# A change to a kernel

A Trainium2 kernel in Tile for eight cores. Each change is traced through the code before it is run; then its result is given, and at the end why.

## The inputs

From the reference program:

~~~python
D_MODEL = 1024
BATCH = 1
SEQ = 1024
DEPTH = 1
PLE_DIM = 256
CONV_HEADS = 8
CONV_HEAD_DIM = 64
CONV_WIDTH = CONV_HEADS * CONV_HEAD_DIM
CONV_K = 3
MLA_HEADS = 8
Q_LORA = 256
KV_LORA = 128
QK_NOPE = 64
QK_ROPE = 32
V_HEAD = 64
MLA_WIDTH = MLA_HEADS * V_HEAD
D_MIX = CONV_WIDTH + MLA_WIDTH
D_IN = 3 * CONV_WIDTH + Q_LORA + KV_LORA + QK_ROPE
D_FF = 2816
FFN_CONV_K = 3
Q_BLOCK = 128
ROPE_THETA = 10000.0
EPS = 1e-6
kernel_name = "hybrid_shortconv_mla_convffn_ple"
_first_inputs = setup_float32
_narrow_inputs = setup_float32
~~~

The reference program's inputs, by name, type and shape, before any split over the cores:

~~~text
x: bfloat16 [1, 1024, 1024]
p: bfloat16 [1, 1, 1024, 256]
norm_mix_g: bfloat16 [1, 1024]
w_in: bfloat16 [1, 1024, 1952]
conv_w: bfloat16 [1, 3, 512]
q_norm_g: bfloat16 [1, 256]
w_uq: bfloat16 [1, 256, 768]
kv_norm_g: bfloat16 [1, 128]
w_ukv: bfloat16 [1, 128, 1024]
w_o: bfloat16 [1, 1024, 1024]
norm_ffn_g: bfloat16 [1, 1024]
w_up: bfloat16 [1, 1024, 5632]
ffn_conv_w: bfloat16 [1, 3, 5632]
ffn_conv_b: bfloat16 [1, 5632]
w_down: bfloat16 [1, 2816, 1024]
ple_norm_g: bfloat16 [1, 1024]
w_ple_gate: bfloat16 [1, 1024, 1024]
w_ple_proj: bfloat16 [1, 256, 1024]
final_norm_g: bfloat16 [1024]
~~~

## The kernel

This version passes the check below. Parts that the changes do not touch are left out, as marked.

~~~python
import ml_dtypes
import numpy as np
import concourse.bass as bass
import concourse.tile as tile
from concourse import mybir
from concourse.libnrt import CoreAddress, get_dma_mask_from_physical, logical_to_physical_core_id
BF = mybir.dt.bfloat16
F32 = mybir.dt.float32
ALU = mybir.AluOpType
ACTF = mybir.ActivationFunctionType
AX = mybir.AxisListType
G8 = [list(range(8))]
D = 1024
T = 128
NH = 8
EPS = 1e-6
DFF = 2816
PW = DFF // 4
FW = 384
def input_shard_spec():
    sh = ("core_a", "core_b", "hbm")
    return {"p": (None, None, sh, None)}
def kernel(tc, ins, outs):
    nc = tc.nc
    out = outs[0]
    pid = nc.partition_id()
    E = mybir.EngineType
    par = pid % 2
# ... lines 29 to 47 left out
    with ExitStack() as es:
# ... lines 49 to 51 left out
        def after(i, j):
            tc.add_manual_dep(i.ins, j.ins.name, mybir.DependencyInfo(mybir.DependencyClass.Sync, mybir.DependencyReason.DATA),
                              reason="keep the DMA engines free for the exchange")
        nc.scalar.preload_act_table(ACTF.Exp)
        ident = cst.tile([128, 128], BF, name="ident")
        nc.scalar.dma_start(out=ident[:], in_=id_d[:, :])
        rows = cst.tile([8, 128], BF, name="rows")
        nc.scalar.dma_start(out=rows[0:8, :], in_=ins["norm_mix_g"][0].rearrange("(a b) -> a b", b=128))
        XH = act.tile([2, D], BF, name="XH", tag="fct", bufs=4)
        nc.scalar.dma_start(out=XH[0:1, :], in_=x[0, bass.ds((pid * T + 1023) % 1024, 1), :])
        nc.scalar.dma_start(out=XH[1:2, :], in_=x[0, bass.ds((pid * T + 128) % 1024, 1), :])
        wlat = wts.tile([128, 8, 416], BF, name="wlat")
        nc.sync.dma_start(out=wlat[:, 0:4, :], in_=w_in[:, 0:4, 1536:1952])
        X = act.tile([128, D], BF, name="X")
        nc.sync.dma_start(out=X[:], in_=x[0, bass.ds(pid * T, T), :])
        nc.sync.dma_start(out=wlat[:, 4:8, :], in_=w_in[:, 4:8, 1536:1952])
        wukv = wts.tile([128, 1024], BF, name="wukv")
        nc.sync.dma_start(out=wukv[:], in_=ins["w_ukv"][0])
        rows1 = cst.tile([16, 128], BF, name="rows1")
        tb = cst.tile([128, 64], F32, name="tb")
        nc.sync.dma_start(out=tb[:], in_=tbl_d[bass.ds(pid * T, T), :])
        wuq = wts.tile([128, 2, 768], BF, name="wuq")
# ... lines 74 to 77 left out
        hmk = cst.tile([128, 2], F32, name="hmk")
        late = []
        def big(nm):
            return wts.tile([128, 2048], BF, tag="big", bufs=16, name=nm)
        rows2 = cst.tile([16, 128], BF, name="rows2")
        frow = cst.tile([4, 2 * FW], BF, name="frow")
        emk = cst.tile([128, 2], F32, name="emk")
        P_t = act.tile([128, 256], BF, name="P_t")
# ... lines 86 to 94 left out
        def small():
            if smalls:
                o, i_ = smalls.pop(0)
                late.append(nc.sync.dma_start(out=o, in_=i_))
# ... lines 99 to 122 left out
        wup = wts.tile([128, 8, 2 * FW], BF, name="wup")
        w_up = ins["w_up"][0].rearrange("(kt k) n -> k kt n", k=128)
        for gu in range(2):
            late.append(nc.sync.dma_start(out=wup[:, :, 128 + 256 * gu:384 + 256 * gu], in_=w_up[:, :, bass.ds(win + gu * DFF + 64, 256)]))
        wpp = wts.tile([128, 2, D], BF, name="wpp")
        late.append(nc.sync.dma_start(out=wpp[:], in_=ins["w_ple_proj"][0].rearrange("(kt k) n -> k kt n", k=128)))
        wg = []
        late2, late3, late4, late5 = [], [], [], []
        w_gt = ins["w_ple_gate"][0].rearrange("(kt k) n -> k kt n", k=128)
        def w_gate(a, b):
            for i in range(a, b):
                v = big(f"wg{i}")[:].rearrange("k (kt n) -> k kt n", kt=2)
                (late, late, late4, late5)[i].append(nc.sync.dma_start(out=v, in_=w_gt[:, i * 2:(i + 1) * 2, :]))
                wg.extend([v[:, 0, :], v[:, 1, :]])
# ... lines 137 to 162 left out
        gfin = wts.tile([128, D], BF, name="gfin")
        late5.append(nc.sync.dma_start(out=gfin[:], in_=ins["final_norm_g"].rearrange("(o n) -> o n", o=1).broadcast_to([128, D])))
        mhalf = cst.tile([128, 2], F32, name="mhalf")
        nc.gpsimd.memset(mhalf[:], -0.5)
        def rstd_of(ms, n=128, nm="", add=None):
            r = act.tile([n, 1], F32, name="rstd" + nm)
            if add is not None:
                me = act.tile([n, 1], F32, name="mse" + nm)
                nc.gpsimd.tensor_scalar(out=me[:], in0=ms, scalar1=add, scalar2=None, op0=ALU.add)
                ms = me[:]
            nc.gpsimd.tensor_tensor(out=r[:], in0=ms, in1=mhalf[0:n, 0:1], op=ALU.pow)
            return r
        junk = act.tile([128, D], BF, name="junk")
        KH = [(0, 2), (2, 4), (4, 8)]
        kTh = [act.tile([98, 8, b - a, T], BF, name=f"kT{a}") for a, b in KH]
        kOf = [(i, h - a) for i, (a, b) in enumerate(KH) for h in range(a, b)]
        vA = act.tile([128, 8, 520], BF, name="vA")
        qT = act.tile([98, 8, T], BF, name="qT")
        yT = act.tile([128, 8, T], BF, name="yT")
        x2 = act.tile([128, D], F32, name="x2")
        wtmp = cst.tile([128, 1], F32, name="wtmp")
        pj = act.tile([128, D], F32, name="pj")
        ALL = {E.PE, E.DVE, E.Activation}
        SC = 96.0 ** -0.5
        zz = act.tile([128, 512], BF, name="zz", tag="pt", bufs=4)
        nc.gpsimd.memset(zz[:], 0.0)
        ones = act.tile([128, 128], F32, name="ones")
        nc.gpsimd.memset(ones[:], 1.0)
        kO = act.tile([98, 8, T], BF, name="kO", tag="kO")
        nc.gpsimd.memset(kO[96:98, :, :], 1.0)
        vO = act.tile([128, 8, 65], BF, name="vO")
        nc.gpsimd.memset(vO[:, :, 64:65], 1.0)
        kvs = ExitStack()
        cc = kvs.enter_context(tc.collective(replica_groups=G8, shared_outs=[k[:] for k in kTh] + [vA[:]], sems=4))
        wu8 = wukv[:].rearrange("l (h c) -> l h c", h=8)
        wq8 = wuq[:].rearrange("l k (h c) -> l k h c", h=8)
        with tc.psum_pool(name="ps1", bufs=1) as ps, tc.manual_schedule(engines=ALL | {E.Pool}):
            def tpose(dst, src, n=128):
                nc.tensor.transpose(dst, src, ident[0:n, 0:n])
            gv = cst.tile([128, 40], F32, name="gv")
            fcw = cst.tile([128, 6, 4], F32, name="fcw")
            vp = ps.tile([128, 40], BF, name="vp", tag="tp", bufs=2)
            lp = ps.tile([128, 512], F32, name="mm", bufs=5)
            cv0 = ps.tile([128, 3, 130], F32, name="cv")
            def spin(n, w=390):
                for _ in range(n):
                    nc.tensor.matmul(cv0[:].rearrange("a b c -> a (b c)")[:, 0:w], zz[:, 0:128], zz[:, 0:w], start=True, stop=True)
            spin(8)
            tpose(vp[:, 0:8], rows[0:8, :], 8)
            hT = act.tile([128, 8, 128], BF, name="hT", tag="H")
            hTn = act.tile([128, 8, 130], BF, name="hTn")
            hpA = ps.tile([128, 5, 128], BF, name="tp", bufs=2)
            hpB = ps.tile([128, 3, 128], BF, name="tp", bufs=2)
            ms = act.tile([128, 2], F32, name="ms")
# ... lines 217 to 220 left out
            msx = act.tile([128, 1], F32, name="msx")
# ... lines 222 to 230 left out
            def rstd_lat(m, nm):
                me = act.tile([128, 1], F32, name="mse" + nm)
                nc.gpsimd.tensor_scalar(out=me[:], in0=msx[:], scalar1=EPS, scalar2=m, op0=ALU.mult, op1=ALU.add)
                return rstd_of(me[:], nm=nm)
# ... lines 235 to 237 left out
            dgx = act.tile([128, 128], F32, name="dgx")
            nc.scalar.activation(dgx[:], ident[:], ACTF.Copy, scale=rs[:])
            lq = ps.tile([128, 512], F32, name="mm", bufs=5)
            for kt in range(8):
                nc.tensor.matmul(lq[:, 0:256], hT[:, kt, :], wlat[:, kt, 0:256], start=kt == 0, stop=kt == 7)
            rbp = ps.tile([128, 128], F32, name="mm", bufs=5)
            nc.tensor.matmul(rbp[:], ones[:], dgx[:], start=True, stop=True)
            rb = act.tile([128, 128], F32, name="rb")
            mk = act.tile([128, 1], F32, name="mk")
            nc.scalar.activation(junk[:, 0:128], lp[:, 256:384], ACTF.Square, scale=128.0 ** -0.5, accum_out=mk[:])
            rk = rstd_lat(mk[:], "k")
            mq = act.tile([128, 1], F32, name="mq")
# ... lines 250 to 252 left out
            vp = ps.tile([128, 40], BF, name="vp", tag="tp", bufs=2)
            tpose(vp[:, 0:15], rows1[0:15, :], 15)
            nc.scalar.copy(gv[:, 8:23], vp[:, 0:15])
            hhp = ps.tile([128, 8, 2], BF, name="hhp", tag="tp", bufs=2)
            for kt in range(8):
                tpose(hhp[:, kt, :], XH[:, kt * 128:(kt + 1) * 128], 2)
            tbr = cst.tile([128, 64], F32, name="tbr")
            nc.vector.tensor_scalar(out=tbr[:], in0=tb[:], scalar1=rs[:], scalar2=None, op0=ALU.mult)
            def rope(dst, src, h, nm, tb=tb):
                t1 = act.tile([128, h, 32], F32, name="rt1" + nm, tag="fct" if h == 8 else "rt1", bufs=4 if h == 8 else 1)
                t2 = act.tile([128, h, 32], F32, name="rt2" + nm, tag="fct" if h == 8 else "rt2", bufs=4 if h == 8 else 1)
                nc.vector.tensor_tensor(out=t1[:], in0=src, in1=tb[:, 0:32].unsqueeze(1).broadcast_to([128, h, 32]), op=ALU.mult)
                nc.vector.tensor_tensor(out=t2[:, :, 0:16], in0=src[:, :, 16:32],
                                        in1=tb[:, 32:48].unsqueeze(1).broadcast_to([128, h, 16]), op=ALU.mult)
                nc.vector.tensor_tensor(out=t2[:, :, 16:32], in0=src[:, :, 0:16],
                                        in1=tb[:, 48:64].unsqueeze(1).broadcast_to([128, h, 16]), op=ALU.mult)
                nc.vector.tensor_tensor(out=dst, in0=t1[:], in1=t2[:], op=ALU.add)
            krt = act.tile([128, 1, 32], BF, name="krt")
            rope(krt[:], lp[:, 384:416].rearrange("a (h b) -> a h b", h=1), 1, "k", tbr)
            spin(2)
            def hTn_(eng, a, b):
                eng.tensor_tensor(out=hTn[:, a:b, 1:129], in0=hT[:, a:b, :],
                                  in1=rb[:].unsqueeze(1).broadcast_to([128, b - a, 128]), op=ALU.mult)
            cN = act.tile([128, 128], BF, name="cN")
            nc.vector.tensor_scalar(out=cN[:], in0=lp[:, 256:384], scalar1=rk[:], scalar2=None, op0=ALU.mult)
            hsq = act.tile([128, 8, 2], F32, name="hsq")
            hht = act.tile([128, 8, 2], F32, name="hht")
            nc.vector.tensor_copy(hht[:], hhp[:])
            nc.vector.tensor_tensor(out=hsq[:], in0=hht[:], in1=hht[:], op=ALU.mult)
            nc.vector.tensor_tensor(out=hht[:], in0=hht[:], in1=gv[:, 0:8].unsqueeze(2).broadcast_to([128, 8, 2]), op=ALU.mult)
            cp = ps.tile([128, 128], BF, name="tp", bufs=2)
            tpose(cp[:], cN[:])
            ssp = ps.tile([128, 8, 2], F32, name="ssp", tag="tp", bufs=2)
            nc.tensor.matmul(ssp[:], ones[:], hsq[:], start=True, stop=True)
            hTn_(nc.vector, 0, 3)
            qN = act.tile([128, 256], BF, name="qN")
            nc.vector.tensor_scalar(out=qN[:], in0=lq[:, 0:256], scalar1=rq[:], scalar2=None, op0=ALU.mult)
            msh = act.tile([128, 2], F32, name="msh")
            nc.vector.tensor_reduce(out=msh[:], in_=ssp[:].rearrange("p k h -> p h k"), axis=AX.X, op=ALU.add)
            hTn_(nc.gpsimd, 5, 8)
            def conv_mm(j, i, dst):
                for kt in range(8):
                    nc.tensor.matmul(dst, wcv[j // 2][i][:, kt, (j % 2) * 128:(j % 2 + 1) * 128], hTn[:, kt, :], start=kt == 0, stop=kt == 7)
            xss = {}
            def conv_sb(j, ct, a=0, b=3):
                if a == 0:
                    xss[j] = act.tile([128, 3, 130], F32, name="xs", bufs=2)
                nc.scalar.copy(xss[j][:, a:b, :], ct)
            def conv_ops(j):
                xs = xss[j]
                u = act.tile([128, 130], F32, name="u", bufs=2)
                t = act.tile([128, 128], F32, name="cvt", bufs=2)
                t2 = [act.tile([128, 128], F32, name="cvt2", bufs=2) for _ in range(2)]
                def tap(k, dst):
                    return lambda: nc.gpsimd.tensor_scalar(out=dst[:], in0=u[:, k:k + 128], scalar1=gv[:, 11 + 4 * k + j:12 + 4 * k + j],
                                                           scalar2=None, op0=ALU.mult)
                def add(k):
                    return lambda: nc.gpsimd.tensor_tensor(out=t[:], in0=t[:], in1=t2[k][:], op=ALU.add)
                return [lambda: nc.gpsimd.tensor_tensor(out=u[:], in0=xs[:, 0, :], in1=xs[:, 1, :], op=ALU.mult),
                        tap(0, t), tap(1, t2[0]), tap(2, t2[1]), add(0), add(1),
                        lambda: nc.gpsimd.tensor_tensor(out=yT[:, j, :], in0=xs[:, 2, 1:129], in1=t[:], op=ALU.mult)]
            def conv_dve(j):
                xs = xss[j]
                u = act.tile([128, 130], F32, name="u", bufs=2)
                nc.vector.tensor_tensor(out=u[:], in0=xs[:, 0, :], in1=xs[:, 1, :], op=ALU.mult)
                t = act.tile([128, 128], F32, name="cvt", bufs=2)
                nc.vector.tensor_scalar(out=t[:], in0=u[:, 0:128], scalar1=gv[:, 11 + j:12 + j], scalar2=None, op0=ALU.mult)
                for k in (1, 2):
                    nc.vector.scalar_tensor_tensor(out=t[:], in0=u[:, k:k + 128], scalar=gv[:, 11 + 4 * k + j:12 + 4 * k + j], in1=t[:],
                                                   op0=ALU.mult, op1=ALU.add)
                nc.vector.tensor_tensor(out=yT[:, j, :], in0=xs[:, 2, 1:129], in1=t[:], op=ALU.mult)
            def ksend(i):
                a, b = KH[i]
                return cc.remote_dma_broadcast_einops(
                    kTh[i][:].rearrange("d r h t -> d r (h t)"), kO[:, a:b, :].rearrange("d h t -> d (h t)"),
                    remote_sem=cc.sems[i], repeat="R p f -> S p R f")
            kps = []
            for h0, h1 in ((0, 2), (2, 4)):
                kp = ps.tile([96, h1 - h0, 128], F32, name="mm", bufs=5)
                nc.tensor.matmul(kp[64:96], krt[:, 0, :], ident[:].unsqueeze(1).broadcast_to([128, h1 - h0, 128]), start=True, stop=True)
                kps.append(kp)
            cT = act.tile([128, 128], BF, name="cT")
            nc.scalar.activation(cT[:], cp[:], ACTF.Copy, scale=gv[:, 8:9])
            qp = ps.tile([128, 2, 128], BF, name="tp", bufs=2)
            qnT = act.tile([128, 2, 128], BF, name="qnT")
            for k in range(2):
                tpose(qp[:, k, :], qN[:, k * 128:(k + 1) * 128])
            nc.vector.tensor_tensor(out=qnT[:], in0=qp[:], in1=gv[:, 9:11].unsqueeze(2).broadcast_to([128, 2, 128]), op=ALU.mult)
            for i, h0 in enumerate((0, 2)):
                for h in (h0, h0 + 1):
                    nc.tensor.matmul(kps[i][0:64, h - h0, :], wu8[:, h, 0:64], cT[:], start=True, stop=True)
            nc.scalar.copy(kO[0:96, 0:2, :], kps[0][:])
            inc = [ksend(0)]
            nc.scalar.copy(kO[0:96, 2:4, :], kps[1][:])
            inc.append(ksend(1))
            rh = act.tile([128, 2], F32, name="rh")
            nc.gpsimd.tensor_scalar(out=rh[:], in0=msh[:], scalar1=1.0 / D, scalar2=EPS, op0=ALU.mult, op1=ALU.add)
            nc.gpsimd.tensor_tensor(out=rh[:], in0=rh[:], in1=mhalf[:], op=ALU.pow)
            nc.gpsimd.tensor_tensor(out=rh[:], in0=rh[:], in1=hmk[:], op=ALU.mult)
            hTn_(nc.vector, 3, 5)
            rp = ps.tile([128, 8, 32], F32, name="mm", bufs=5)
            for k in range(2):
                nc.tensor.matmul(rp[:], qnT[:, k, :], wq8[:, k, :, 64:96], start=k == 0, stop=k == 1)
            k4 = ps.tile([96, 4, 128], F32, name="mm", bufs=5)
            nc.tensor.matmul(k4[64:96], krt[:, 0, :], ident[:].unsqueeze(1).broadcast_to([128, 4, 128]), start=True, stop=True)
            for h in range(4, 8):
                nc.tensor.matmul(k4[0:64, h - 4, :], wu8[:, h, 0:64], cT[:], start=True, stop=True)
            vp2 = ps.tile([128, 512], F32, name="mm", bufs=5)
            nc.tensor.matmul(vp2[:], cT[:], wu8[:, :, 64:128], start=True, stop=True)
            nc.scalar.copy(kO[0:96, 4:8, :], k4[:])
            nc.scalar.copy(vO[:, :, 0:64], vp2[:].rearrange("t (h c) -> t h c", h=8))
            inc.append(ksend(2))
            trig = cc.last_trigger
            qrt = act.tile([128, 8, 32], BF, name="qrt")
            rope(qrt[:], rp[:], 8, "q")
            nc.vector.tensor_tensor(out=hTn[:, :, 0:130:129], in0=hht[:], in1=rh[:].unsqueeze(1).broadcast_to([128, 8, 2]), op=ALU.mult)
            qps = [ps.tile([96, 2, 128], F32, name="mm", bufs=5) for _ in range(4)]
            for h in range(8):
                for k in range(2):
                    nc.tensor.matmul(qps[h // 2][0:64, h % 2, :], wq8[:, k, h, 0:64], qnT[:, k, :], start=k == 0, stop=k == 1)
            for h in range(8):
                nc.tensor.matmul(qps[h // 2][64:96, h % 2, :], qrt[:, h, :], ident[:], start=True, stop=True)
            for i in range(4):
                (nc.vector.tensor_copy if i % 2 == 0 else nc.scalar.copy)(qT[0:96, 2 * i:2 * i + 2, :], qps[i][:])
            with kvs:
                incv = cc.remote_dma_broadcast_einops(vA[:], vO[:].rearrange("t h c -> t (h c)"),
                                                      remote_sem=cc.sems[3], repeat="R p f -> S p R f")
                for dm in late:
                    after(dm, trig)
                for i, n, dst in ((0, inc[0], kTh[0][:]), (1, inc[1], kTh[1][:]), (2, inc[2], kTh[2][:]), (3, incv, vA[:])):
                    cc.wait_inc(cc.sems[i], n, acquire=[dst])
        yM = act.tile([128, 8, 64], BF, name="yM")
        x1 = act.tile([128, D], F32, name="x1")
        x1b = act.tile([128, D], BF, name="H")
        m1 = act.tile([128, 4], F32, name="m1")
        hfO = act.tile([128, 8, T], BF, name="hfO", tag="kO")
        hfT = act.tile([128, 64 * T], BF, name="hfT")
        HC = [(0, 1), (1, 2), (2, 4), (4, 6), (6, 8)]
        hfA = [hfT[:, a * 8 * T:b * 8 * T].rearrange("p (r k t) -> p r k t", r=8, k=b - a) for a, b in HC]
        hfk = [hfA[i][:, :, kt - a, :] for i, (a, b) in enumerate(HC) for kt in range(a, b)]
        hfs = ExitStack()
        with tc.psum_pool(name="ps2", bufs=1, reuse_waits="tile") as ps, tc.manual_schedule(engines=ALL | {E.Pool}):
            nms, s1t, m3s, pts, os_ = {}, {}, {}, {}, {}
            def S(i):
                h, n = i // 2, i % 2
                s1 = s1t[i] = ps.tile([128, 512], F32, name="s1", bufs=3)
                nc.tensor.matmul(s1[:], qT[0:96, h, :], kTh[kOf[h][0]][0:96, n * 4:(n + 1) * 4, kOf[h][1], :], start=True, stop=True)
            def R(i):
                b, c = i // 4, i % 4
                if c == 0:
                    nms[b] = act.tile([128, 2, 2], F32, name="nm", bufs=2)
                nc.vector.tensor_reduce(out=nms[b][:, c // 2, c % 2:c % 2 + 1], in_=s1t[i][:], axis=AX.X, op=ALU.max, negate=True)
            def M(b):
                m3 = m3s[b] = act.tile([128, 2, 2], BF, name="m3", bufs=2)
                mm = act.tile([128, 2], F32, name="mmn", bufs=2)
                for e in range(2):
                    nc.gpsimd.tensor_scalar(out=mm[:, e:e + 1], in0=nms[b][:, e, 0:1], scalar1=nms[b][:, e, 1:2], scalar2=None, op0=ALU.min)
                nc.gpsimd.tensor_copy(m3[:, :, 0], mm[:])
                nc.gpsimd.tensor_tensor(out=m3[:, :, 1], in0=mm[:], in1=m3[:, :, 0], op=ALU.subtract)
            def mp_(b):
                mp = ps.tile([2, 2, 128], BF, name="mp", bufs=1)
                for i in range(2):
                    nc.tensor.transpose(mp[:, i, :], m3s[b][:, i, :], ident[:])
                nc.scalar.copy(qT[96:98, b * 2:b * 2 + 2, :], mp[:])
            def s2_(h, n):
                s2 = ps.tile([128, 4, 128], F32, name="s2", bufs=2)
                for r in range(4):
                    nc.tensor.matmul(s2[:, r, :], kTh[kOf[h][0]][:, n * 4 + r, kOf[h][1], :], qT[:, h, :], start=True, stop=True)
                pt = pts[h, n] = act.tile([128, 4, 128], BF, name="pt", bufs=4)
                nc.scalar.activation(pt[:], s2[:], ACTF.Exp, scale=SC)
            def o_(h, n):
                b, i = h // 2, h % 2
                if i == 0 and n == 0:
                    os_[b] = ps.tile([128, 2, 65], F32, name="o", bufs=1)
                for r in range(4):
                    nc.tensor.matmul(os_[b][:, i, :], pts[h, n][:, r, :], vA[:, n * 4 + r, h * 65:(h + 1) * 65],
                                     start=n == 0 and r == 0, stop=n == 1 and r == 3)
            def N(b):
                o = os_[b]
                rz = act.tile([128, 2], F32, name="rz", bufs=2)
                nc.vector.reciprocal(rz[:], o[:, :, 64])
                nc.vector.tensor_tensor(out=yM[:, b * 2:b * 2 + 2, :], in0=o[:, :, 0:64],
                                        in1=rz[:].unsqueeze(2).broadcast_to([128, 2, 64]), op=ALU.mult)
            def y_(b):
                yp = ps.tile([128, 128], BF, name="yp", tag="mp", bufs=1)
                nc.tensor.transpose(yp[:], yM[:, 2 * b:2 * b + 2, :].rearrange("a b c -> a (b c)"), ident[:])
                nc.scalar.copy(yT[:, 4 + b, :], yp[:])
            def rows_T():
                vp = ps.tile([128, 40], BF, name="vp", tag="mp", bufs=1)
                nc.tensor.transpose(vp[:, 0:16], rows2[:], ident[0:16, 0:16])
                srcs = [frow[:, 128 + 256 * gu + 128 * i:256 + 256 * gu + 128 * i] for i in range(2) for gu in range(2)]
                srcs += [frow[:, bass.ds(par * 640, 128)], frow[:, bass.ds(640 - par * 640, 128)]]
                for i, src in enumerate(srcs):
                    nc.tensor.transpose(vp[:, 16 + i * 4:20 + i * 4], src, ident[0:4, 0:4])
                nc.scalar.copy(gv[:, 24:40], vp[:, 0:16])
                nc.scalar.copy(fcw[:].rearrange("p i k -> p (i k)"), vp[:, 16:40])
            op = []
            hx = slice(0, 512), slice(512, 768), slice(768, 1024)
            def x_():
                for n in range(3):
                    op.append(ps.tile([128, 512], F32, name="s1", bufs=3)[:, 0:hx[n].stop - hx[n].start])
                    nc.tensor.matmul(op[n], ident[:], X[:, hx[n]], start=True, stop=False)
            def w_(kt, last=False, ns=(0, 1, 2)):
                for n in ns:
                    nc.tensor.matmul(op[n], yT[:, kt, :], wo[kt][:, hx[n]], start=False, stop=last)
            cvt = {}
            def cv_(j, c, t=None, k=None):
                t = j if t is None else t
                k = c if k is None else k
                if k == 0:
                    cvt[t] = ps.tile([128, 3, 130], F32, name="cv", bufs=1)
                conv_mm(j, (0, 2, 1)[c], cvt[t][:, k, :])
            pq = []
            hfc = []
            def pump(n):
                for f in pq[:n]:
                    f()
                del pq[:n]
            def SR(i):
                S(i)
                if i % 4 == 3 and i > 8:
                    N(i // 4 - 2)
                R(i)
                if i % 4 == 3:
                    M(i // 4)
                    if i == 7:
                        hfc.append(hfs.enter_context(tc.collective(replica_groups=G8, shared_outs=[hfT[:]], sems=5)))
                    pump(4)
# ... lines 481 to 551 left out
            rows_T()
            nc.scalar.activation(wtmp[:], pts[7, 1][:, 0, 0:1], ACTF.Silu)
            for kt in (1, 4, 5, 2):
                w_(kt)
# ... lines 556 to 559 left out
            ms1 = act.tile([128, 1], F32, name="msf")
            def sq1(n):
                nc.scalar.activation(junk[:, hx[n]], op[n], ACTF.Square, scale=float(D) ** -0.5, accum_out=m1[:, n:n + 1])
            sq1(0)
            sq1(2)
            nc.vector.tensor_copy(x1b[:, hx[1]], op[1])
            sqj = act.tile([128, 256], F32, name="gt", tag="fct", bufs=4)
            nc.vector.tensor_tensor_reduce(out=sqj[:], in0=x1b[:, hx[1]], in1=x1b[:, hx[1]], scale=1.0 / D, scalar=EPS,
                                           op0=ALU.mult, op1=ALU.add, accum_out=m1[:, 1:2])
            nc.vector.tensor_scalar(out=ms1[:], in0=m1[:, 0:1], scalar1=m1[:, 1:2], scalar2=m1[:, 2:3], op0=ALU.add, op1=ALU.add)
            r1 = rstd_of(ms1[:], nm="f")
            nc.scalar.copy(x1b[:, hx[0]], op[0])
            nc.vector.tensor_copy(x1b[:, hx[2]], op[2])
            dg = act.tile([128, 128], BF, name="dg")
            nc.vector.tensor_scalar(out=dg[:], in0=ident[:], scalar1=r1[:], scalar2=None, op0=ALU.mult)
            for n in range(3):
                nc.scalar.copy(x1[:, hx[n]], op[n])
        with tc.psum_pool(name="ps3", bufs=1, reuse_waits="tile") as ps:
            pjp = [ps.tile([128, 512], F32, name="pj", bufs=2) for _ in range(2)]
            pp = ps.tile([128, 2, 128], BF, name="pp")
            spt = ps.tile([128, 256], F32, name="spin")
            with hfs:
                cc = hfc[0]
                incs = []
                def send(c):
                    incs.append(cc.remote_dma_broadcast_einops(
                        hfA[c].rearrange("p r a t -> p r (a t)"), hfO[:, HC[c][0]:HC[c][1], :].rearrange("p a t -> p (a t)"),
                        remote_sem=cc.sems[c], repeat="R p f -> S p R f"))
                    if c == 3:
                        for dm in late2:
                            after(dm, cc.last_trigger)
                wsp = wup[:, 0, :]
                with tc.manual_schedule(engines={E.PE, E.DVE, E.Activation}):
                    for _ in range(5):
                        nc.tensor.matmul(spt[:], wsp[:, 128:256], wsp[:, 128:384], start=True, stop=True)
                    for c, (a, b) in enumerate(HC):
                        hp = ps.tile([128, 2, 128], F32, name="tp", bufs=4)
                        for kt in range(a, b):
                            nc.tensor.matmul(hp[:, kt - a, :], x1b[:, kt * 128:(kt + 1) * 128], dg[:], start=True, stop=True)
                        if c in (1, 3):
                            for kt in range(a, b):
                                nc.scalar.activation(hfO[:, kt, :], hp[:, kt - a, :], ACTF.Copy, scale=gv[:, 24 + kt:25 + kt])
                        else:
                            nc.vector.tensor_tensor(out=hfO[:, a:b, :], in0=hp[:, 0:b - a, :],
                                                    in1=gv[:, 24 + a:24 + b].unsqueeze(2).broadcast_to([128, b - a, 128]), op=ALU.mult)
                        send(c)
                with tc.manual_schedule(engines={E.PE, E.DVE, E.Activation}):
                    pT = act.tile([128, 2, 128], BF, name="pT")
                    for k in range(2):
                        nc.tensor.transpose(pp[:, k, :], P_t[:, k * 128:(k + 1) * 128], ident[:])
                    nc.scalar.copy(pT[:], pp[:])
                    for _ in range(3):
                        nc.tensor.matmul(spt[:], wsp[:, 128:256], wsp[:, 128:384], start=True, stop=True)
                    for n in range(2):
                        for k in range(2):
                            nc.tensor.matmul(pjp[n][:], pT[:, k, :], wpp[:, k, n * 512:(n + 1) * 512], start=k == 0, stop=k == 1)
                    for _ in range(2):
                        nc.tensor.matmul(spt[:], wsp[:, 128:256], wsp[:, 128:384], start=True, stop=True)
                    for n in range(2):
                        nc.scalar.copy(pj[:, n * 512:(n + 1) * 512], pjp[n][:])
                for c in range(len(HC)):
                    cc.wait_inc(cc.sems[c], incs[c], acquire=[hfA[c]])
        sT = act.tile([128, 4, 8, T], BF, name="sT", tag="vA")
        sA = [sT[:, 0], sT[:, 1], sT[64:128, 2], sT[64:128, 3]]
        wtap = act.tile([128, 2], F32, name="wtap")
        sB = act.tile([128, D], BF, name="sB")
        nc.gpsimd.memset(sB[64:128, :], 0.0)
        with tc.collective(replica_groups=G8, shared_outs=[sT[:]], sems=4) as cc:
          with tc.psum_pool(name="ps4", bufs=1, reuse_waits="tile") as ps, tc.manual_schedule(engines=ALL | {E.Pool}):
            incs = []
            def up_tile():
                return ps.tile([128, 8, 128], F32, name="up", bufs=4)
            def center(a, w, n):
                t = act.tile([128, D], F32, name="fct", bufs=4)[:, 0:n]
                nc.scalar.activation(t, a, ACTF.Identity, bias=w[3], scale=w[1])
                return t
            def outer(t, a, w, n):
                nc.vector.scalar_tensor_tensor(out=t[:, 1:n], in0=a[:, 0:n - 1], scalar=w[0], in1=t[:, 1:n], op0=ALU.mult, op1=ALU.add)
                nc.vector.scalar_tensor_tensor(out=t[:, 0:n - 1], in0=a[:, 1:n], scalar=w[2], in1=t[:, 0:n - 1], op0=ALU.mult, op1=ALU.add)
            def conv(a, w, n):
                t = center(a, w, n)
                outer(t, a, w, n)
                return t
            def taps(i):
                return [fcw[:, i, k:k + 1] for k in range(4)]
            def send(i, src, dms):
                incs.append(cc.remote_dma_broadcast_einops(sA[i], src.rearrange("c (r t) -> c r t", r=8),
                                                           remote_sem=cc.sems[i], rearrange="R P S F -> S P R F"))
                for dm in dms:
                    after(dm, cc.last_trigger)
            nc.vector.tensor_tensor(out=wtap[:], in0=fcw[:, 5, 0:3:2], in1=emk[:], op=ALU.mult)
            def up(i, seq):
                ab = [up_tile() for _ in range(2)]
                for kt, gu in seq:
                    for n in range(2):
                        nc.tensor.matmul(ab[gu][:, n * 4:(n + 1) * 4, :], wup[:, kt, 128 + 256 * gu + 128 * i:256 + 256 * gu + 128 * i],
                                         hfk[kt][:, n * 4:(n + 1) * 4, :], start=kt == 0, stop=kt == 7)
                return [a[:].rearrange("c r t -> c (r t)") for a in ab]
            def glu(i, ts, dms):
                nc.scalar.activation(ts[0], ts[0], ACTF.Silu)
                sO = act.tile([128, D], BF, name="sO", bufs=2)
                nc.gpsimd.tensor_tensor(out=sO[:], in0=ts[0], in1=ts[1], op=ALU.mult)
                send(i, sO[:], dms)
            ab0 = up(0, [(kt, gu) for kt in range(8) for gu in range(2)])
            t0 = [None, conv(ab0[1], taps(1), D)]
            t0[0] = conv(ab0[0], taps(0), D)
            ab1 = up(1, [(kt, gu) for gu in (1, 0) for kt in range(8)])
            t1 = [None, conv(ab1[1], taps(3), D)]
            glu(0, t0, late3)
            t1[0] = conv(ab1[0], taps(2), D)
            glu(1, t1, late4)
            a = up_tile()
            for kt in range(8):
                for n in range(2):
                    nc.tensor.matmul(a[:, n * 4:(n + 1) * 4, :], wup[:, kt, bass.ds(par * 640, 128)],
                                     hfk[kt][:, n * 4:(n + 1) * 4, :], start=kt == 0, stop=kt == 7)
            tA = conv(a[:].rearrange("c r t -> c (r t)"), taps(4), D)
            a = up_tile()
            af = a[:].rearrange("c r t -> c (r t)")
            for kt in range(8):
                w = wup[:, kt, bass.ds(640 - par * 640, 128)]
                nc.tensor.matmul(a[:, 0:4, :], w, hfk[kt][:, bass.ds(par * 4, 4), :], start=kt == 0, stop=kt == 7)
                i = [k for k, (x0, x1_) in enumerate(HC) if x0 <= kt < x1_][0]
                m = HC[i][1] - HC[i][0]
                o = HC[i][0] * 8 * T + (kt - HC[i][0]) * T + 3 * m * T + T - 1
                nc.tensor.matmul(af[:, 512:514], w, hfT[:, o:o + (m - 1) * T + 2:(m - 1) * T + 1], start=kt == 0, stop=kt == 7)
            t = conv(af[:, 0:512], taps(5), 512)
            eg = act.tile([128, 2], F32, name="eg")
            nc.vector.tensor_tensor(out=eg[:], in0=af[:, 512:514], in1=wtap[:], op=ALU.mult)
            nc.vector.tensor_tensor(out=t[:, 0:512:511], in0=t[:, 0:512:511], in1=eg[:], op=ALU.add)
            sgA = act.tile([128, D], F32, name="fct", bufs=4)[64:128]
            nc.scalar.activation(sgA, tA[0:64], ACTF.Silu)
            sO = act.tile([128, D], BF, name="sO", bufs=2)
            nc.vector.tensor_tensor(out=sO[64:128, :], in0=sgA, in1=tA[64:128], op=ALU.mult)
            send(2, sO[64:128, :], [])
            sg = act.tile([128, D], F32, name="fct", bufs=4)[64:128, 0:512]
# ... lines 696 to 698 left out
          for i in range(4):
            cc.wait_inc(cc.sems[i], incs[i], acquire=[sA[i]])
        nc.scalar.copy(sT[0:64, 2, 0:4, :], sT[64:128, 2, 4:8, :])
        nc.scalar.activation(wtmp[64:128], sT[64:128, 2, 0, 0:1], ACTF.Sigmoid)
        bS = act.tile([128, 2, T], BF, name="bS")
# ... lines 704 to 706 left out
        x2b = act.tile([128, D], BF, name="H")
        ppT = act.tile([128, 8, T], BF, name="ppT")
        with tc.psum_pool(name="ps5", bufs=1, reuse_waits="tile") as ps, \
# ... lines 710 to 712 left out
            gps = [ps.tile([128, 512], F32, name=f"gp{q}")[:, 0:cols[q].stop - cols[q].start] for q in range(2)]
            hp = [ps.tile([128, 2, 256], F32, name="tp", bufs=2)]
            hp.append(ps.tile([128, 2, 256], F32, name="tp", bufs=2))
            dn = [ps.tile([128, 512], F32, name=f"dn{n}")[:, 0:dcol[n].stop - dcol[n].start] for n in range(3)]
            gps.append(ps.tile([128, 512], F32, name="gp2")[:, 0:256])
            m2 = act.tile([128, 4], F32, name="m2")
            def dn_(i, n):
                for r in range(len(wd[i])):
                    nc.tensor.matmul(dn[n], bS[:, r, :] if i == 3 else sT[:, i, r, :], wd[i][r][:, dcol[n]],
                                     start=(i == 0 and r == 0), stop=(i == 3 and r == 1))
            def x2_(n):
                nc.vector.tensor_tensor(out=x2b[:, dcol[n]], in0=dn[n], in1=x1[:, dcol[n]], op=ALU.add)
            def sq2(n):
                nc.scalar.activation(junk[:, dcol[n]], x2b[:, dcol[n]], ACTF.Square, scale=float(D) ** -0.5, accum_out=m2[:, n:n + 1])
            def x2f(n):
                nc.vector.tensor_tensor(out=x2[:, dcol[n]], in0=dn[n], in1=x1[:, dcol[n]], op=ALU.add)
            def t2_(c):
                if c >= 2:
                    hp.append(ps.tile([128, 2, 256], F32, name="tp", bufs=2))
                for i in range(2):
                    nc.tensor.matmul(hp[c][:, i, 0:128], x2b[:, (2 * c + i) * 128:(2 * c + i + 1) * 128], ident[:], start=True, stop=True)
            def ev(c):
                if c % 2 == 0:
                    for i in range(2):
                        kt = 2 * c + i
                        nc.scalar.activation(ppT[:, kt, :], hp[c][:, i, 0:128], ACTF.Copy, scale=gv[:, 32 + kt:33 + kt])
                else:
                    nc.vector.tensor_tensor(out=ppT[:, 2 * c:2 * c + 2, :], in0=hp[c][:, :, 0:128],
                                            in1=gv[:, 32 + 2 * c:34 + 2 * c].unsqueeze(2).broadcast_to([128, 2, 128]), op=ALU.mult)
            def gate(q, k0, k1):
                for kt in range(k0, k1):
                    nc.tensor.matmul(gps[q], ppT[:, kt, :], wg[kt][:, cols[q]], start=kt == 0, stop=kt == 7)
# ... lines 745 to 767 left out
            ms2 = act.tile([128, 1], F32, name="msp")
# ... lines 769 to 774 left out
            gps.append(ps.tile([128, 512], F32, name="dn0")[:, 0:128])
# ... lines 776 to 778 left out
            m4 = act.tile([128, 4], F32, name="m4")
            m5 = act.tile([128, 2], F32, name="m5")
            gts = {}
            def sg_(q):
                gts[q] = act.tile([128, 512], F32, name="gt", tag="fct", bufs=4)[:, 0:cols[q].stop - cols[q].start]
                nc.scalar.activation(gts[q], gps[q], ACTF.Sigmoid, scale=r2[:])
            def mu_(q):
                nc.vector.tensor_tensor(out=gts[q], in0=gts[q], in1=pj[:, cols[q]], op=ALU.mult)
            def ad_(q):
                nc.vector.tensor_tensor(out=x3[:, cols[q]], in0=gts[q], in1=x2[:, cols[q]], op=ALU.add)
            def sq(q, sl):
                nc.scalar.activation(junk[:, sl], x3[:, sl], ACTF.Square, scale=float(D) ** -0.5, accum_out=m4[:, q:q + 1])
            def fin(q):
                nc.gpsimd.tensor_tensor(out=xg[:, cols[q]], in0=x3[:, cols[q]], in1=gfin[:, cols[q]], op=ALU.mult)
# ... lines 793 to 808 left out
            oO = act.tile([128, D], BF, name="oO")
            nc.vector.tensor_scalar(out=oO[:, 0:640], in0=xg[:, 0:640], scalar1=rz[:], scalar2=None, op0=ALU.mult)
            nc.scalar.activation(oO[:, 640:1024], xg[:, 640:1024], ACTF.Copy, scale=rz[:])
        with ExitStack():
            oA = act.tile([128, 8, D], BF, name="oA", tag="hfT")
            rows_of = out[0].rearrange("(r t) n -> t r n", r=8)
            with tc.collective(replica_groups=G8, shared_outs=[oA[:]], sems=7) as cc:
                def route(arm, src, dst):
                    base = arm.logical - arm.logical % 8
                    a, b = (logical_to_physical_core_id(base + r, arm.node_id_4) for r in (src, dst))
                    return CoreAddress.from_physical(b), get_dma_mask_from_physical(a, b)
                for arm in tc.SwitchCoreId([E.Pool, E.SP, E.Activation], n=128):
                    rank = arm.logical % 8
                    if rank == 0:
                        cc.wait_entry_barrier(synchronizes=[])
                        nc.sync.dma_start(out=rows_of[:, 0, :], in_=oO[:])
                        for g, (r0, r1) in enumerate(((1, 2), (2, 3), (3, 4), (4, 5), (5, 6), (6, 7), (7, 8))):
                            total = sum(bin(route(arm, r, 0)[1]).count("1") for r in range(r0, r1))
                            cc.wait_inc(cc.sems[g], total, acquire=[oA[:, r0:r1, :]])
                            (nc.sync if r0 < 4 else nc.scalar).dma_start(out=rows_of[:, r0:r1, :], in_=oA[:, r0:r1, :])
                    else:
# ... lines 830 to 833 left out
~~~

## The check

Each version is built for the chip and then run in the instruction-level simulator with its race detector on. The run must end, and the outputs must be finite and agree with the reference within bounds. A version can fail by a data race, a semaphore race, a deadlock, NaN or inf, wrong values, a read of memory that it has not written, or a refusal by the build. The simulator fills memory that was never written with NaN and refuses most reads of bytes that still belong to an earlier tile. Tile gives a tile its slot at its first write; tiles of one tag take their slots in the order in which the code first writes them, while other ready work may be reordered; a deadlock over slots is found when the kernel is built.

## Change 1, to the kernel above

~~~diff
--- before.py
+++ after.py
@@ -284,7 +284,6 @@
             tpose(cp[:], cN[:])
             ssp = ps.tile([128, 8, 2], F32, name="ssp", tag="tp", bufs=2)
             nc.tensor.matmul(ssp[:], ones[:], hsq[:], start=True, stop=True)
-            hTn_(nc.vector, 0, 3)
             qN = act.tile([128, 256], BF, name="qN")
             nc.vector.tensor_scalar(out=qN[:], in0=lq[:, 0:256], scalar1=rq[:], scalar2=None, op0=ALU.mult)
             msh = act.tile([128, 2], F32, name="msh")
@@ -333,14 +332,14 @@
                 kps.append(kp)
             cT = act.tile([128, 128], BF, name="cT")
             nc.scalar.activation(cT[:], cp[:], ACTF.Copy, scale=gv[:, 8:9])
+            for i, h0 in enumerate((0, 2)):
+                for h in (h0, h0 + 1):
+                    nc.tensor.matmul(kps[i][0:64, h - h0, :], wu8[:, h, 0:64], cT[:], start=True, stop=True)
             qp = ps.tile([128, 2, 128], BF, name="tp", bufs=2)
             qnT = act.tile([128, 2, 128], BF, name="qnT")
             for k in range(2):
                 tpose(qp[:, k, :], qN[:, k * 128:(k + 1) * 128])
             nc.vector.tensor_tensor(out=qnT[:], in0=qp[:], in1=gv[:, 9:11].unsqueeze(2).broadcast_to([128, 2, 128]), op=ALU.mult)
-            for i, h0 in enumerate((0, 2)):
-                for h in (h0, h0 + 1):
-                    nc.tensor.matmul(kps[i][0:64, h - h0, :], wu8[:, h, 0:64], cT[:], start=True, stop=True)
             nc.scalar.copy(kO[0:96, 0:2, :], kps[0][:])
             inc = [ksend(0)]
             nc.scalar.copy(kO[0:96, 2:4, :], kps[1][:])
@@ -349,7 +348,7 @@
             nc.gpsimd.tensor_scalar(out=rh[:], in0=msh[:], scalar1=1.0 / D, scalar2=EPS, op0=ALU.mult, op1=ALU.add)
             nc.gpsimd.tensor_tensor(out=rh[:], in0=rh[:], in1=mhalf[:], op=ALU.pow)
             nc.gpsimd.tensor_tensor(out=rh[:], in0=rh[:], in1=hmk[:], op=ALU.mult)
-            hTn_(nc.vector, 3, 5)
+            hTn_(nc.vector, 0, 3)
             rp = ps.tile([128, 8, 32], F32, name="mm", bufs=5)
             for k in range(2):
                 nc.tensor.matmul(rp[:], qnT[:, k, :], wq8[:, k, :, 64:96], start=k == 0, stop=k == 1)
@@ -357,14 +356,12 @@
             nc.tensor.matmul(k4[64:96], krt[:, 0, :], ident[:].unsqueeze(1).broadcast_to([128, 4, 128]), start=True, stop=True)
             for h in range(4, 8):
                 nc.tensor.matmul(k4[0:64, h - 4, :], wu8[:, h, 0:64], cT[:], start=True, stop=True)
-            vp2 = ps.tile([128, 512], F32, name="mm", bufs=5)
-            nc.tensor.matmul(vp2[:], cT[:], wu8[:, :, 64:128], start=True, stop=True)
             nc.scalar.copy(kO[0:96, 4:8, :], k4[:])
-            nc.scalar.copy(vO[:, :, 0:64], vp2[:].rearrange("t (h c) -> t h c", h=8))
             inc.append(ksend(2))
             trig = cc.last_trigger
             qrt = act.tile([128, 8, 32], BF, name="qrt")
             rope(qrt[:], rp[:], 8, "q")
+            hTn_(nc.vector, 3, 5)
             nc.vector.tensor_tensor(out=hTn[:, :, 0:130:129], in0=hht[:], in1=rh[:].unsqueeze(1).broadcast_to([128, 8, 2]), op=ALU.mult)
             qps = [ps.tile([96, 2, 128], F32, name="mm", bufs=5) for _ in range(4)]
             for h in range(8):
@@ -374,6 +371,9 @@
                 nc.tensor.matmul(qps[h // 2][64:96, h % 2, :], qrt[:, h, :], ident[:], start=True, stop=True)
             for i in range(4):
                 (nc.vector.tensor_copy if i % 2 == 0 else nc.scalar.copy)(qT[0:96, 2 * i:2 * i + 2, :], qps[i][:])
+            vp2 = ps.tile([128, 512], F32, name="mm", bufs=5)
+            nc.tensor.matmul(vp2[:], cT[:], wu8[:, :, 64:128], start=True, stop=True)
+            nc.scalar.copy(vO[:, :, 0:64], vp2[:].rearrange("t (h c) -> t h c", h=8))
             with kvs:
                 incv = cc.remote_dma_broadcast_einops(vA[:], vO[:].rearrange("t h c -> t (h c)"),
                                                       remote_sem=cc.sems[3], repeat="R p f -> S p R f")
@@ -385,6 +385,7 @@
         x1 = act.tile([128, D], F32, name="x1")
         x1b = act.tile([128, D], BF, name="H")
         m1 = act.tile([128, 4], F32, name="m1")
+        pT = act.tile([128, 2, 128], BF, name="pT")
         hfO = act.tile([128, 8, T], BF, name="hfO", tag="kO")
         hfT = act.tile([128, 64 * T], BF, name="hfT")
         HC = [(0, 1), (1, 2), (2, 4), (4, 6), (6, 8)]
@@ -445,6 +446,10 @@
                 for i, src in enumerate(srcs):
                     nc.tensor.transpose(vp[:, 16 + i * 4:20 + i * 4], src, ident[0:4, 0:4])
                 nc.scalar.copy(gv[:, 24:40], vp[:, 0:16])
+                pp = ps.tile([128, 2, 128], BF, name="pp", tag="mp", bufs=1)
+                for k in range(2):
+                    nc.tensor.transpose(pp[:, k, :], P_t[:, k * 128:(k + 1) * 128], ident[:])
+                nc.scalar.copy(pT[:], pp[:])
                 nc.scalar.copy(fcw[:].rearrange("p i k -> p (i k)"), vp[:, 16:40])
             op = []
             hx = slice(0, 512), slice(512, 768), slice(768, 1024)
@@ -574,61 +579,61 @@
             nc.vector.tensor_scalar(out=dg[:], in0=ident[:], scalar1=r1[:], scalar2=None, op0=ALU.mult)
             for n in range(3):
                 nc.scalar.copy(x1[:, hx[n]], op[n])
-        with tc.psum_pool(name="ps3", bufs=1, reuse_waits="tile") as ps:
+        with tc.psum_pool(name="ps3", bufs=1, reuse_waits="tile") as ps, tc.manual_schedule(engines={E.PE, E.DVE, E.Activation}):
+            cc = hfc[0]
+            incs = []
+            wsp = wup[:, 0, :]
+            def send(c):
+                incs.append(cc.remote_dma_broadcast_einops(
+                    hfA[c].rearrange("p r a t -> p r (a t)"), hfO[:, HC[c][0]:HC[c][1], :].rearrange("p a t -> p (a t)"),
+                    remote_sem=cc.sems[c], repeat="R p f -> S p R f"))
+                if c == 3:
+                    for dm in late2:
+                        after(dm, cc.last_trigger)
+            hps = [ps.tile([128, 2, 128], F32, name="tp", bufs=4) for _ in range(4)]
             pjp = [ps.tile([128, 512], F32, name="pj", bufs=2) for _ in range(2)]
-            pp = ps.tile([128, 2, 128], BF, name="pp")
             spt = ps.tile([128, 256], F32, name="spin")
-            with hfs:
-                cc = hfc[0]
-                incs = []
-                def send(c):
-                    incs.append(cc.remote_dma_broadcast_einops(
-                        hfA[c].rearrange("p r a t -> p r (a t)"), hfO[:, HC[c][0]:HC[c][1], :].rearrange("p a t -> p (a t)"),
-                        remote_sem=cc.sems[c], repeat="R p f -> S p R f"))
-                    if c == 3:
-                        for dm in late2:
-                            after(dm, cc.last_trigger)
-                wsp = wup[:, 0, :]
-                with tc.manual_schedule(engines={E.PE, E.DVE, E.Activation}):
-                    for _ in range(5):
-                        nc.tensor.matmul(spt[:], wsp[:, 128:256], wsp[:, 128:384], start=True, stop=True)
-                    for c, (a, b) in enumerate(HC):
-                        hp = ps.tile([128, 2, 128], F32, name="tp", bufs=4)
-                        for kt in range(a, b):
-                            nc.tensor.matmul(hp[:, kt - a, :], x1b[:, kt * 128:(kt + 1) * 128], dg[:], start=True, stop=True)
-                        if c in (1, 3):
-                            for kt in range(a, b):
-                                nc.scalar.activation(hfO[:, kt, :], hp[:, kt - a, :], ACTF.Copy, scale=gv[:, 24 + kt:25 + kt])
-                        else:
-                            nc.vector.tensor_tensor(out=hfO[:, a:b, :], in0=hp[:, 0:b - a, :],
-                                                    in1=gv[:, 24 + a:24 + b].unsqueeze(2).broadcast_to([128, b - a, 128]), op=ALU.mult)
-                        send(c)
-                with tc.manual_schedule(engines={E.PE, E.DVE, E.Activation}):
-                    pT = act.tile([128, 2, 128], BF, name="pT")
-                    for k in range(2):
-                        nc.tensor.transpose(pp[:, k, :], P_t[:, k * 128:(k + 1) * 128], ident[:])
-                    nc.scalar.copy(pT[:], pp[:])
-                    for _ in range(3):
-                        nc.tensor.matmul(spt[:], wsp[:, 128:256], wsp[:, 128:384], start=True, stop=True)
-                    for n in range(2):
-                        for k in range(2):
-                            nc.tensor.matmul(pjp[n][:], pT[:, k, :], wpp[:, k, n * 512:(n + 1) * 512], start=k == 0, stop=k == 1)
-                    for _ in range(2):
-                        nc.tensor.matmul(spt[:], wsp[:, 128:256], wsp[:, 128:384], start=True, stop=True)
-                    for n in range(2):
-                        nc.scalar.copy(pj[:, n * 512:(n + 1) * 512], pjp[n][:])
-                for c in range(len(HC)):
-                    cc.wait_inc(cc.sems[c], incs[c], acquire=[hfA[c]])
+            for n in range(2):
+                for k in range(2):
+                    nc.tensor.matmul(pjp[n][:], pT[:, k, :], wpp[:, k, n * 512:(n + 1) * 512], start=k == 0, stop=k == 1)
+            for _ in range(5):
+                nc.tensor.matmul(spt[:], wsp[:, 128:256], wsp[:, 128:384], start=True, stop=True)
+            for c, (a, b) in enumerate(HC):
+                hp = hps[c] if c < 4 else ps.tile([128, 2, 128], F32, name="tp", bufs=4)
+                for kt in range(a, b):
+                    nc.tensor.matmul(hp[:, kt - a, :], x1b[:, kt * 128:(kt + 1) * 128], dg[:], start=True, stop=True)
+                if c in (1, 3):
+                    for kt in range(a, b):
+                        nc.scalar.activation(hfO[:, kt, :], hp[:, kt - a, :], ACTF.Copy, scale=gv[:, 24 + kt:25 + kt])
+                else:
+                    nc.vector.tensor_tensor(out=hfO[:, a:b, :], in0=hp[:, 0:b - a, :],
+                                            in1=gv[:, 24 + a:24 + b].unsqueeze(2).broadcast_to([128, b - a, 128]), op=ALU.mult)
+                send(c)
+            for n in range(2):
+                nc.scalar.copy(pj[:, n * 512:(n + 1) * 512], pjp[n][:])
+        ups = ExitStack()
+        ps = ups.enter_context(tc.psum_pool(name="ps4", bufs=1, reuse_waits="tile"))
+        def up_tile():
+            return ps.tile([128, 8, 128], F32, name="up", bufs=4)
+        def wup_(kt, i, gu):
+            return wup[:, kt, 128 + 256 * gu + 128 * i:256 + 256 * gu + 128 * i]
+        abs_ = [[up_tile() for _ in range(2)] for _ in range(2)]
+        with tc.manual_schedule(engines={E.PE}):
+            for i in range(2):
+                for kt in range(8):
+                    for gu in range(2):
+                        nc.tensor.matmul(abs_[i][gu][:, bass.ds(pid, 1), :], wup_(kt, i, gu), hfO[:, kt, :], start=kt == 0, stop=kt == 7)
+        with hfs:
+            for c in range(len(HC)):
+                cc.wait_inc(cc.sems[c], incs[c], acquire=[hfA[c]])
         sT = act.tile([128, 4, 8, T], BF, name="sT", tag="vA")
         sA = [sT[:, 0], sT[:, 1], sT[64:128, 2], sT[64:128, 3]]
         wtap = act.tile([128, 2], F32, name="wtap")
         sB = act.tile([128, D], BF, name="sB")
         nc.gpsimd.memset(sB[64:128, :], 0.0)
         with tc.collective(replica_groups=G8, shared_outs=[sT[:]], sems=4) as cc:
-          with tc.psum_pool(name="ps4", bufs=1, reuse_waits="tile") as ps, tc.manual_schedule(engines=ALL | {E.Pool}):
+          with ups, tc.manual_schedule(engines=ALL | {E.Pool}):
             incs = []
-            def up_tile():
-                return ps.tile([128, 8, 128], F32, name="up", bufs=4)
             def center(a, w, n):
                 t = act.tile([128, D], F32, name="fct", bufs=4)[:, 0:n]
                 nc.scalar.activation(t, a, ACTF.Identity, bias=w[3], scale=w[1])
@@ -648,13 +653,13 @@
                 for dm in dms:
                     after(dm, cc.last_trigger)
             nc.vector.tensor_tensor(out=wtap[:], in0=fcw[:, 5, 0:3:2], in1=emk[:], op=ALU.mult)
+            runs = [((1 - pid // 4) * 4, 4), ((pid // 4) * 4 + (1 - (pid // 2) % 2) * 2, 2), (pid // 2 * 2 + 1 - par, 1)]
             def up(i, seq):
-                ab = [up_tile() for _ in range(2)]
                 for kt, gu in seq:
-                    for n in range(2):
-                        nc.tensor.matmul(ab[gu][:, n * 4:(n + 1) * 4, :], wup[:, kt, 128 + 256 * gu + 128 * i:256 + 256 * gu + 128 * i],
-                                         hfk[kt][:, n * 4:(n + 1) * 4, :], start=kt == 0, stop=kt == 7)
-                return [a[:].rearrange("c r t -> c (r t)") for a in ab]
+                    for o, n in runs:
+                        nc.tensor.matmul(abs_[i][gu][:, bass.ds(o, n), :], wup_(kt, i, gu), hfk[kt][:, bass.ds(o, n), :],
+                                         start=kt == 0, stop=kt == 7)
+                return [a[:].rearrange("c r t -> c (r t)") for a in abs_[i]]
             def glu(i, ts, dms):
                 nc.scalar.activation(ts[0], ts[0], ACTF.Silu)
                 sO = act.tile([128, D], BF, name="sO", bufs=2)
~~~

### Trace

1. Hunks in diff order.
 - a: removes `hTn_(nc.vector, 0, 3)` before `qN` (DVE; `hT`, `rb`, `hTn[:, 0:3]`).
 - b: moves the `kps` matmuls ahead of the `qp` transposes (PE; tags "mm" and "tp").
 - c: `hTn_(nc.vector, 0, 3)` replaces `3, 5` before `rp`.
 - d: removes `vp2` ahead of `kO[0:96, 4:8, :]`, and puts `hTn_(nc.vector, 3, 5)` after the query rope.
 - e: puts `vp2` and its copy to `vO` after the `qps` evacuations (tag "mm", five buffers).
 - f: allocates `pT` early in `act`.
 - g: in `rows_T`, adds `pp` under tag "mp", `bufs=1`, two transposes and a copy to `pT`.
 - h: rewrites ps3: no `pp`, `hps` made up front, `pjp` matmuls first, `hfs` left open.
 - i: opens ps4 early, with four "up" tiles and matmuls of the core's own block from `hfO`; the waits follow.
 - j: `with ups` replaces the pool opening, and `up_tile` leaves.
 - k: `up` covers the other seven blocks by `runs` of 4, 2 and 1.

2. Hunks a, c, d: does any reader of `hTn` come before its new writers? The three ranges are still written: 0–3 and 3–5 on DVE, 5–8 on Pool. The edge columns `hTn[:, :, 0:130:129]` are written after them and are disjoint from columns 1–128. The printed reader is `conv_mm`, called through `cv_`, which is defined in ps2. Nothing printed between the old and new places reads `hTn`. This closes.

3. Hunk b: the `kps[i][0:64, ...]` matmuls read `cT`, written by the activation just above, and `wu8`. `kp[64:96]` was written earlier, in another 32-partition quadrant from partitions 0–63, so the `start=True` of one does not clear the other's bits. The "tp" order is `cp`, `ssp`, `qp`: `qp` takes the slot of `cp`, whose reader is the `cT` activation, issued earlier on ACT. No cycle.

4. Hunk e: does moving `vp2` close a cycle over the five "mm" slots? First writes go `lp`, `lq`, `rbp`, `kps[0]`, `kps[1]`, then `rp`, `k4`, `qps[0..3]`, `vp2`. Under a simple rotation `rp` follows `lp`, `k4` follows `lq`, `qps[0]` follows `rbp`, `qps[1]` and `qps[2]` follow the two `kps`, `qps[3]` follows `rp`, and `vp2` follows `k4`.
 The printed readers (the `mk` activation, the key rope, `cN`, `qN`, the `kO` copies, the query rope) all stand earlier on their engines than the new tile's consumer. The `rb` evacuation is in left-out lines, but `hTn_` reads `rb` before the `qps` matmuls. `vO` is complete before `incv` is issued. This closes.

5. Hunks f and g: `pT` is [128, 2, 128] bf16, 512 bytes per partition, and was already a tile of `act` before the change, so no space sum is needed. `pp` is bf16 in PSUM, a transpose of bf16 `P_t`, 128 × 128 per piece, legal for PE. ACT may read PSUM. The question is the slot of `pp`.

6. `rows_T` after the change, by engine:
 - PE: transposes of `rows2` into `vp[:, 0:16]`, six transposes into `vp[:, 16:40]`, then two into `pp`.
 - ACT: `nc.scalar.copy(gv[:, 24:40], vp[:, 0:16])`, then `nc.scalar.copy(pT[:], pp[:])`, then `nc.scalar.copy(fcw[:]..., vp[:, 16:40])`.
 `vp` is `ps.tile([128, 40], BF, name="vp", tag="mp", bufs=1)` and `pp` is `tag="mp", bufs=1`. Both use the one slot of "mp". `pp` gets it at its first write, the transpose with k=0, once `vp` is released. A release depends on all accessors of the tile, and the last accessor of `vp` is the `fcw` copy.

7. Could the `fcw` copy run before the `pT` copy? `rows_T()` is called in ps2, under `tc.manual_schedule(engines=ALL | {E.Pool})`, and `ALL = {E.PE, E.DVE, E.Activation}`. ACT therefore keeps the written order, and the Trainium skill's PSUM page says the ScalarE queue is strict FIFO.
 The chain: the `fcw` copy stands behind the `pT` copy on ACT; the `pT` copy needs both `pp` transposes on PE; the first of them needs the "mp" slot; the slot needs the release of `vp`; the release needs the `fcw` copy. The cycle has no exit.

8. Could `pp` find another slot? `bufs=1` is given at every printed use of "mp" (`mp`, `yp`, `vp`, `pp`), so there is one. Nor does the free space left in the 2 KiB bank (`vp` uses 80 bytes, `pp` 512) help, since slots are counted by tag. The earlier users `mp` and `yp` have their single reader copy straight after the transposes and do not form this shape. In the unchanged `rows_T`, both reads of `vp` were followed by no other "mp" tile. The cycle stands on every core and every schedule.

9. Hunk h: PSUM in ps3 is four "tp" banks, two "pj" and one "spin", seven of eight. The fifth `tp` tile follows `hps[0]`, evacuated at c=0. `pjp` reads `wpp`, whose DMA is in `late`, ordered after the key trigger and not after anything in ps3. `send` uses the collective entered at i=7, and `hfs` is still open. No second cycle shows.

10. Hunk i: four "up" tiles of 4 KiB are two banks each, eight in all. The own-block group (`bass.ds(pid, 1)`, 128 columns, kt 0 to 7) is the only open group in its bank, and it reads `hfO`, which the sends also only read. Its sum is finished before `up` runs, and a later `start=True` clears bits, not data, so that block keeps its values.

11. Hunk k, core 0: `runs` is (4, 4), (2, 2), (1, 1). Blocks 4–7 fill the second bank. Blocks 2–3 and block 1 lie together with block 0 in the first bank.
 At kt=0 the run (2, 2) starts and sets its bits; then the run (1, 1) starts with `start=True` and clears the bits of the whole bank, blocks 2–3 included. At kt=1 blocks 2–3, with `start=False`, find clear bits and overwrite, so their kt=0 term is lost. From kt=2 they add. The PSUM page states this: two groups open at once in one bank and quadrant cannot both use the starting flag. Core 7 has runs (0, 4), (4, 2), (6, 1), with the same loss in blocks 4–5. This is a second fault, with finite wrong values on a chip, reached only if the kernel gets built and runs.

12. Ranking: step 7 is a slot cycle met when the kernel is built, certain in any order that manual scheduling permits. Step 11 would give wrong values on a chip, but needs a run. The forecast is a deadlock: the `pp` transpose waits for the slot of `vp`, whose last read is queued behind the copy of `pp`.

Verdict before the run: it deadlocks (chance of passing: 2 in 100).

### Result

The version deadlocked.

~~~text
concourse.bass_interp.DeadlockException: Deadlock detected!
Tile pp_910 (needed by I-911, InstMatmult from kernel.py::451) is waiting for a slot of tag 'mp' of pool 'ps2' (bufs=1); all of that tag's slots are held by vp_901.
If the tiles on a line above must be live at the same time, raise bufs= for their tag or give some of them another tag.
Core 0, ins I-178, InstDMACopy from kernel.py::142 deadlocked waiting for instruction I-993, InstRemoteDMABroadcastHostgenTriggerAnt from kernel.py::587 to complete in instruction I-178
Core 0, ins I-179, InstDMACopy from kernel.py::142 deadlocked waiting for instruction I-993, InstRemoteDMABroadcastHostgenTriggerAnt from kernel.py::587 to complete in instruction I-179
Core 0, ins I-179, InstDMACopy from kernel.py::142 deadlocked waiting for instruction I-178, InstDMACopy from kernel.py::142 to start in instruction I-179
Core 0, ins I-180, InstDMACopy from kernel.py::142 deadlocked waiting for instruction I-179, InstDMACopy from kernel.py::142 to start in instruction I-180
Core 0, ins I-183, InstDMACopy from kernel.py::149 deadlocked waiting for instruction I-993, InstRemoteDMABroadcastHostgenTriggerAnt from kernel.py::587 to complete in instruction I-183
Core 0, ins I-185, InstDMACopy from kernel.py::149 deadlocked waiting for instruction I-993, InstRemoteDMABroadcastHostgenTriggerAnt from kernel.py::587 to complete in instruction I-185
Core 0, ins I-185, 
~~~

## Trying a fix

Step 7 found this: `pp_910` is `pp`, line 451's matmult its first transpose, and `vp_901` the holder of the one 'mp' slot. The `fcw` copy must precede the `pT` copy. Step 11's bit clearing needs its own mend, since a build alone would expose it. The message is cut.

~~~diff
--- before.py
+++ after.py
@@ -447,9 +447,9 @@
                     nc.tensor.transpose(vp[:, 16 + i * 4:20 + i * 4], src, ident[0:4, 0:4])
                 nc.scalar.copy(gv[:, 24:40], vp[:, 0:16])
+                nc.scalar.copy(fcw[:].rearrange("p i k -> p (i k)"), vp[:, 16:40])
                 pp = ps.tile([128, 2, 128], BF, name="pp", tag="mp", bufs=1)
                 for k in range(2):
                     nc.tensor.transpose(pp[:, k, :], P_t[:, k * 128:(k + 1) * 128], ident[:])
                 nc.scalar.copy(pT[:], pp[:])
-                nc.scalar.copy(fcw[:].rearrange("p i k -> p (i k)"), vp[:, 16:40])
             op = []
             hx = slice(0, 512), slice(512, 768), slice(768, 1024)
@@ -659,5 +659,5 @@
                     for o, n in runs:
                         nc.tensor.matmul(abs_[i][gu][:, bass.ds(o, n), :], wup_(kt, i, gu), hfk[kt][:, bass.ds(o, n), :],
-                                         start=kt == 0, stop=kt == 7)
+                                         start=kt == 0 and n > 1, stop=kt == 7)
                 return [a[:].rearrange("c r t -> c (r t)") for a in abs_[i]]
             def glu(i, ts, dms):
~~~

Both reads of `vp` now precede `pp`, so the slot is released before its transpose. In `up`, the run of 2 clears the shared bank once; the run of 1 then overwrites at kt=0 and adds afterwards, while the finished own block keeps its data. The run of 4 has its own bank. Remaining risks are the early `P_t` and `wpp` loads in partly unseen queue order and dynamic PSUM slices. These weigh less than the two closed faults. Chance of passing: 72 in 100.

The patched version stopped with an error in the simulator.

~~~text
concourse.bass_interp.WorkerFailure: Worker process crashed during simulation: 1 (exit code 1), 2 (exit code 1), 3 (exit code 1), 4 (exit code 1), 6 (exit code 1), 7 (exit code 1), 8 (exit code 1)
Worker 1 raised RuntimeError: I-1103: start=False matmul into up_1006 outside an open accumulation group in that PSUM bank (none started, already stopped, or the data belongs to another group): missing start=True?
(The other workers' errors are in this exception's `raised`, and on stderr.)
~~~

### A second try, on top of the first

The run passed the build without the slot cycle, so the first fault is gone. The second part of the first patch fell short. The message names a `start=False` write to an 'up' tile outside an open group. At kt=0 the run of 1 opened no group and wrote columns that the run of 2 had not started. At kt=7 the run of 2 sent `stop=True` before the last matmul of the run of 1. The message does not say which kt I-1103 is, but the second point fits its text (already stopped), and it comes from interleaving two runs in one bank. A repair must keep the run of 2 from stopping between two matmuls of the run of 1, for example by giving each run its own start and stop and closing it before its neighbour starts. Making `runs` the outer loop does so for both calls of `up`.

~~~diff
--- before.py
+++ after.py
@@ -656,8 +656,8 @@
             runs = [((1 - pid // 4) * 4, 4), ((pid // 4) * 4 + (1 - (pid // 2) % 2) * 2, 2), (pid // 2 * 2 + 1 - par, 1)]
             def up(i, seq):
-                for kt, gu in seq:
-                    for o, n in runs:
+                for o, n in runs:
+                    for kt, gu in seq:
                         nc.tensor.matmul(abs_[i][gu][:, bass.ds(o, n), :], wup_(kt, i, gu), hfk[kt][:, bass.ds(o, n), :],
-                                         start=kt == 0 and n > 1, stop=kt == 7)
+                                         start=kt == 0, stop=kt == 7)
                 return [a[:].rearrange("c r t -> c (r t)") for a in abs_[i]]
             def glu(i, ts, dms):
~~~

Every run now goes through kt 0 to 7 with its own start and stop, so no bank holds two open groups of one tile. Each later start clears bits but not the finished neighbour's data, as with the own block. Both orders in `seq` visit kt upwards for each gate half. PE waits for all chunks within the first run, but the sends already stand earlier, so no cycle follows. A fault hidden further on, in the reuse of banks or the loads, remains possible. Chance of passing: 80 in 100.

The patched version passed the check.

The last run confirms that both faults are cured for the check; the patched version was not run on a chip. It adds more order than needed: PE needs the last chunk before the first run ends, so only the first run's matmuls can still follow the chunks as they arrive, and the other two runs come after it. The second try's "must" is too strong for the chip: two groups may be interleaved in one bank on disjoint columns if only the first matmul issued there starts. The run of 4 could stay interleaved with the run of 2, since they use different banks. No hunk was tested alone.

## Why change 1 failed

Tile frees a slot only after the last access of the tile that holds it; the counts are in the code. Before the change, no other "mp" tile stood between the two reads of `vp`.

The second rule is the Trainium skill's, on its PSUM page: a starting matmul clears the bits of its bank over the quadrants it writes, but not the data. Finished groups may share a bank; groups that are open together in one bank and quadrant may not each start.

On a chip. The build stops while the instructions are being ordered, so no program exists and nothing reaches a chip.

The trace in hindsight. Steps 6 and 7 decided it, and step 8 rightly ruled out a second slot.

Step 11's second fault was never run with its own flags. Its arithmetic holds for core 0: runs (2, 2) and (1, 1) share a bank. The first try took the starting flag from the run of 1 but left the two runs interleaved, and the simulator refused a `start=False` matmul. By the PSUM page that flag choice keeps the sums, because the run of 1 finds clear bits at kt=0 and `last_mm` has no effect on the hardware; the refusal was therefore about the checker's account of open groups. By that rule the first try had already cured step 11's fault for a chip, and the second try only made the check accept the groups. In the patched version each run is closed before the next one starts in its bank.

The deadlock itself does not test the claims of steps 2 to 5, 9 and 10. The patched version keeps those lines, apart from the moved `fcw` copy, and passed as a whole. It relies on step 10's point that a later start leaves the finished own block's data alone. Step 2 leaned on printed readers only, with the calls of `cv_` left out.

To carry over. When a tile is added under a tag with `bufs=1` inside a manually ordered block, check that every read of the tag's previous tile stands, on its engine, before any instruction that depends on the new tile. Check separately that, among groups that are open together in one PSUM bank and quadrant, only the first matmul issued starts, and that the groups use disjoint columns. The simulator asks for more than the chip here: it refuses a `start=False` matmul that it counts as outside an open group.
